# A change to a kernel

A Trainium2 kernel in raw Bass. Each change is traced through the code before it is run; then its result is given, and at the end why.

## The inputs

From the reference program:

~~~python
D_MODEL = 1024
BATCH = 1
SEQ = 512
DEPTH = 2
DEC_BATCH = 8
DEC_SEQ = 1
PAST_LEN = 4096
PAGE_SIZE = 128
N_EVEN = (DEPTH + 1) // 2
N_ODD = DEPTH // 2
D_POOL = D_MODEL // 2
POOL_WINDOWS = (2, 4, 8, 16)
N_POOL_GROUPS = len(POOL_WINDOWS)
POOL_GROUP_DIM = D_POOL // N_POOL_GROUPS
POOL_HIST = max(POOL_WINDOWS) - 1
D_CONV = D_MODEL // 2
CONV_WIDTH = 3
CONV_HIST = CONV_WIDTH - 1
D_IN_EVEN = D_POOL + 3 * D_CONV
D_SGU = D_MODEL
CHUNK = 128
N_SGU_HEADS = 8
SGU_HEAD_DIM = D_SGU // N_SGU_HEADS
N_GROUPS = 4
EXPERTS_PER_GROUP = 4
N_EXPERTS = N_GROUPS * EXPERTS_PER_GROUP
TOP_K = 2
D_EXPERT = 512
EPS = 1e-6
kernel_name = "hybrid_pool_conv_sgu_hmoe_step"
_drawn_inputs = setup_inputs
def setup_inputs(seed: int = 0) -> dict:
    key = jax.random.key(seed)
    ks = jax.random.split(key, 24)
    f32 = jnp.float32
    def nrm(k, shape, scale):
        return jax.random.normal(k, shape, f32) * scale
    return {
        "x_prompt": nrm(ks[0], (BATCH, SEQ, D_MODEL), 1.0),
        "x_sample": nrm(ks[1], (DEC_BATCH, DEC_SEQ, D_MODEL), 1.0),
        "state_pool": nrm(ks[2], (N_EVEN, DEC_BATCH, POOL_HIST, D_POOL), 1.0),
        "state_conv": nrm(ks[3], (N_EVEN, DEC_BATCH, CONV_HIST, D_CONV), 1.0),
        "norm_mix": 1.0 + nrm(ks[4], (DEPTH, D_MODEL), 0.05),
        "w_in_even": nrm(ks[5], (N_EVEN, D_MODEL, D_IN_EVEN), D_MODEL ** -0.5),
        "w_pool": nrm(ks[6], (N_EVEN, N_POOL_GROUPS, POOL_GROUP_DIM, POOL_GROUP_DIM), POOL_GROUP_DIM ** -0.5),
        "pool_scale": 1.0 + nrm(ks[7], (N_EVEN, D_POOL), 0.1),
        "conv_w": nrm(ks[8], (N_EVEN, CONV_WIDTH, D_CONV), CONV_WIDTH ** -0.5),
        "w_out_even": nrm(ks[9], (N_EVEN, D_POOL + D_CONV, D_MODEL), (D_POOL + D_CONV) ** -0.5),
        "w_in_odd": nrm(ks[10], (N_ODD, D_MODEL, 2 * D_SGU), D_MODEL ** -0.5),
        "sgu_norm": 1.0 + nrm(ks[11], (N_ODD, D_SGU), 0.05),
        "w_sgu": nrm(ks[12], (N_ODD, N_SGU_HEADS, CHUNK, CHUNK), CHUNK ** -0.5),
        "b_sgu": 1.0 + nrm(ks[13], (N_ODD, N_SGU_HEADS, CHUNK), 0.1),
        "w_out_odd": nrm(ks[14], (N_ODD, D_SGU, D_MODEL), D_SGU ** -0.5),
        "norm_ffn": 1.0 + nrm(ks[15], (DEPTH, D_MODEL), 0.05),
        "w_router_group": nrm(ks[16], (DEPTH, D_MODEL, N_GROUPS), D_MODEL ** -0.5),
        "b_router_group": nrm(ks[17], (DEPTH, N_GROUPS), 0.01),
        "w_router_expert": nrm(ks[18], (DEPTH, D_MODEL, N_EXPERTS), D_MODEL ** -0.5),
        "b_router_expert": nrm(ks[19], (DEPTH, N_EXPERTS), 0.01),
        "w_gate": nrm(ks[20], (DEPTH, N_EXPERTS, D_MODEL, D_EXPERT), D_MODEL ** -0.5),
        "w_up": nrm(ks[21], (DEPTH, N_EXPERTS, D_MODEL, D_EXPERT), D_MODEL ** -0.5),
        "w_down": nrm(ks[22], (DEPTH, N_EXPERTS, D_EXPERT, D_MODEL), D_EXPERT ** -0.5),
        "norm_final": 1.0 + nrm(ks[23], (D_MODEL,), 0.05),
    }
def setup_inputs(seed=0):
    import zlib
    import numpy as np
    out = dict(_drawn_inputs(seed))
    spreads = {}
    factors = {'b_router_group': 6.733, 'b_router_expert': 4.366}
    for name, (base, spread) in spreads.items():
        noise = np.random.default_rng([zlib.crc32(name.encode()), seed]).standard_normal(out[name].shape)
        drawn = base * np.exp(spread * noise) if base else spread * noise
        out[name] = __import__('jax').numpy.asarray(drawn.astype(out[name].dtype))
    for name, factor in factors.items():
        out[name] = (out[name] * factor).astype(out[name].dtype)
    return out
~~~

## The kernel

This version passes the check below. Parts that the changes do not touch are left out, as marked.

~~~python
from contextlib import ExitStack
from functools import partial
import concourse.bass as bass
from concourse import mybir
F32 = mybir.dt.float32
F32R = mybir.dt.float32r
BF16 = mybir.dt.bfloat16
I32 = mybir.dt.int32
U32 = mybir.dt.uint32
ALU = mybir.AluOpType
ACT = mybir.ActivationFunctionType
AX_X = mybir.AxisListType.X
P = 128
D = 1024
# ... lines 15 to 18 left out
NT = 5
ROWS = [P, P, P, P, NS]
KC = D // P
NG, EPG = 4, 4
NE = NG * EPG
DE = 512
FC = DE // P
# ... lines 26 to 30 left out
GATE, UP, DOWN = range(3)
MAX_OVER = 8
MAX_BLOCKS = NE + MAX_OVER
TABLE = MAX_BLOCKS + 2
BIG = -3.0e38
def need(eng, sem, count):
    if isinstance(count, int) and count <= 0:
        return
    eng.wait_ge(sem, count)
# ... lines 40 to 48 left out
def trunk(nc, x_prompt, x_sample, state_pool, state_conv, norm_mix, w_in_even, w_pool, pool_scale,
# ... lines 50 to 52 left out
    with ExitStack() as ctx:
# ... lines 54 to 67 left out
        wbuf = [[full for full, _ in pair] for pair in wpair]
        wbuf_r = [[rounded for _, rounded in pair] for pair in wpair]
# ... lines 70 to 73 left out
        ident = sb("ident", [P, P])
# ... lines 75 to 96 left out
        rs = sb("rs", [P, 5, NT])
# ... lines 98 to 116 left out
        c16 = sb("c16", [P, 5, NE])
        zero16 = sb("zero16", [P, NE])
        over = prod[:, :, :, :].rearrange("p k t e -> p (k t) e")[:, 0:MAX_OVER, :]
        over2 = sb("over2", [P, MAX_OVER, NE])
# ... lines 121 to 125 left out
        eidx = sb("eidx", [P, NE])
# ... lines 127 to 131 left out
        table = sb("table", [P, 2 * TABLE + 1], I32)
# ... lines 133 to 142 left out
        rT = arena_a[:, 0:KC * T].rearrange("p (c t) -> p c t", c=KC)
        xg = [arena_a[:, k * D:(k + 1) * D] for k in range(2)]
        xT_flat = [arena_a_r[:, k:k + D] for k in (2048, 3072)]
        xT_parts = [v.rearrange("p (c s) -> p c s", c=KC) for v in xT_flat]
        act_g = arena_a[:, 4096:4608]
# ... lines 148 to 153 stand in the diff
        hT_lo = arena_b_r[:, :].rearrange("p (c t) -> p c t", c=KC)
        hT_hi = wbuf_r[0][1][:, :].rearrange("p (c t) -> p c t", c=KC)
        pT_r = arena_a_r[:, :].rearrange("p (m t) -> p m t", m=16)
        pT_hi = [[pT_r[:, 12 + c if c < 4 else 4 + c, :] for c in range(KC)],
                 [hT_lo[:, c, :] for c in range(KC)]]
        b_bc = arena_a[:, 8 * T + 2048:8 * T + 3072].rearrange("p (h t) -> p h t", h=NH)
        xs = arena_c[:, :].rearrange("p (j d) -> p j d", j=NT)
# ... lines 161 to 169 left out
        ps = ctx.enter_context(nc.psum_tensor("ps", [P, 8, 512], F32))
# ... lines 171 to 178 left out
        ld_w = [[[sem(f"ld_w{l}{k}{p}") for p in range(2)] for k in range(3)] for l in range(2)]
# ... lines 180 to 194 left out
        wo_done, x_upd = sem("wo_done"), sem("x_upd")
# ... lines 196 to 202 left out
        moe = []
        for l in range(2):
            moe.append({k: sem(f"m{l}_{k}") for k in (
                "onehot", "id_mm", "ids_f", "ids", "xT_mm", "xT_hi", "xT_lo", "h1_mm", "silu", "h3_mm", "hid", "hT_mm", "hT_hi", "hT_lo",
                "gate_hi", "gate_lo", "up_hi", "up_lo", "down_hi", "down_lo",
                "y_mm", "y_out")})
            moe[l]["turn"] = sem(f"m{l}_turn")
            moe[l]["ld_x"] = [sem(f"m{l}_ld_x{p}") for p in range(2)]
            moe[l]["st_y"] = [sem(f"m{l}_st_y{p}") for p in range(2)]
        ld_y = [sem(f"ld_y{j}") for j in range(NT)]
        y_add, results_in = sem("y_add"), sem("results_in")
# ... lines 214 to 216 left out
        quarter_buf = [wbuf[0][0], wbuf[1][0], wbuf[0][0], wbuf[1][0]]
        quarter_lo = [wbuf_r[0][0], wbuf_r[1][0], wbuf_r[0][0], wbuf_r[1][0]]
        chunk_hi = wbuf_r[1][1][:, :].rearrange("p (m c n) -> p m c n", m=4, c=KC)
        half_buf = [wbuf[2][0], wbuf[2][1]]
        half_lo = [wbuf_r[2][0], wbuf_r[2][1]]
        half_hi = [wbuf_r[0][0], wbuf_r[1][1]]
        OUT_ORDER = [[0, 4, 1, 5, 2, 6, 3, 7], list(range(KC))]
# ... lines 224 to 228 left out
        def tok(j):
            return slice(j * P, j * P + ROWS[j])
        def in_cols(w, q):
            return w[0].rearrange("(c p) n -> p c n", p=P)[:, :, q * 512:(q + 1) * 512]
        def as_kn(buf, k):
            return buf[:, 0:4096].rearrange("p (c n) -> p c n", c=k)
        def chunk_of(buf, m):
            return as_kn(buf, KC)[:, :, m * P:(m + 1) * P]
        def piece_of(buf, p):
# ... lines 238 to 246 stand in the diff
        def run_blocks(eng, l, body):
            eng.wait_ge(table_ok, l + 1)
            pairs = load_pairs(eng)
            for b in range(3):
                body(b, b % 2, b, False)
            with eng.Fori(2, pairs) as i:
                body(2 * i - 1, 1, i, False)
                body(2 * i, 0, i, False)
            body(2 * pairs - 1, 1, pairs, True)
            return pairs
        def before_same(b, par, i):
            return b // 2 if isinstance(b, int) else (i - 1 if par == 1 else i)
        def half_up(b, i):
            return (b + 1) // 2 if isinstance(b, int) else i
        def ring_slot(kind, par, g):
# ... lines 262 to 267 stand in the diff
        def small_loads(sp):
            sp.dma_start(raw_hist, state_pool[0].rearrange("b t c -> (b t) c")).then_inc(ld_hist, 16)
            sp.dma_start(raw_chist, state_conv[0].rearrange("b t c -> (b t) c")).then_inc(ld_hist, 16)
            sp.dma_start(raw_ws, w_sgu[0].rearrange("h t s -> t h s")).then_inc(ld_ws, 16)
            sp.dma_start(wpool_sb[:, :, :], w_pool[0].rearrange("g c d -> c g d")).then_inc(ld_small, 16)
            for l in range(2):
                sp.dma_start(wr[:, l, :, 0:NG], w_rg[l].rearrange("(c p) e -> p c e", p=P)).then_inc(ld_small, 16)
                sp.dma_start(wr[:, l, :, NG:], w_re[l].rearrange("(c p) e -> p c e", p=P)).then_inc(ld_small, 16)
            sp.dma_start(br[:, :, 0:NG], b_rg.partition_broadcast(P)).then_inc(ld_small, 16)
            sp.dma_start(br[:, :, NG:], b_re.partition_broadcast(P)).then_inc(ld_small, 16)
            sp.dma_start(w00[:, :], w_sgu[0, :, 0, 0:1].rearrange("h a -> (h a)").partition_broadcast(NS),
                          allow_slow_non_contiguous=True).then_inc(ld_small, 16)
        @block.sync
        def _(sp):
            xp = x_prompt[0].rearrange("(j p) d -> j p d", p=P)
            for j in range(NT):
                src = xp[j] if j < 4 else x_sample.rearrange("b s d -> (b s) d")
                sp.dma_start(x[0:ROWS[j], j, :], src).then_inc(ld_x[j], 16)
            def projections(l, w_in, w_out):
# ... lines 287 to 298 stand in the diff
                for h in range(2):
                    if l == 1:
                        sp.wait_ge(moe[0]["y_mm"], 4 * pairs - 2 + 2 * h)
                    sp.dma_start(as_kn(half_buf[h], KC),
                                 w_out[0].rearrange("(c p) n -> p c n", p=P)[:, :, h * 512:(h + 1) * 512]
                                 ).then_inc(ld_out[h], 16)
                for n in range(2, 4):
# ... lines 306 to 339 stand in the diff
            projections(1, w_in_odd, w_out_odd)
            experts_of(1)
            yp = y_prompt[0].rearrange("(j p) d -> j p d", p=P)
            for j in range(NT):
                if j < BY_POOL:
                    sp.wait_ge(fin_pool, j + 1)
                else:
                    sp.wait_ge(fin_done, j - BY_POOL + 1)
                dst = yp[j] if j < 4 else y_sample.rearrange("b s d -> (b s) d")
                sp.dma_start(dst, x[0:ROWS[j], j, :]).then_inc(fin_st, 16)
            sp.wait_ge(fin_st, 16 * NT)
            sp.wait_ge(out_st, 16 * 6)
            sp.wait_ge(state_st, 32)
        @block.gpsimd
        def _(pool):
            step = Chain(pool, const_step)
            step(pool.memset(ident[:, :], 0.0))
            step(pool.affine_select(out=ident[:, :], in_=ident[:, :], compare_op=ALU.not_equal, fill=1.0,
# ... lines 358 to 370 left out
            pool.iota(eidx[:, :], [[1, NE]], base=0, channel_multiplier=0, **flt)
# ... lines 372 to 397 left out
            for l in range(2):
                m = moe[l]
# ... lines 400 to 411 left out
                def gather_rows(b, par):
                    pool.wait_ge(m["ids"], b + 1)
                    if not isinstance(b, int):
                        pool.sem_inc(m["turn"], 1)
                    pool.indirect_dma_start(
                        out=xg[par], out_offset=None, in_=xrows[:, :],
                        in_offset=bass.IndirectOffsetOnAxis(ap=ids[:, par:par + 1], axis=0)
# ... lines 419 to 424 left out
                def body(b, par, i, last):
# ... lines 426 to 428 left out
                    if isinstance(b, int) and b == 0:
                        return
                    pool.wait_ge(m["y_out"], b)
# ... lines 432 to 438 stand in the diff
                pool.wait_ge(m["st_y"][1], 16 * pairs)
                pool.wait_ge(m["ld_x"][0], 16 * pairs + 16)
# ... lines 441 to 443 left out
                for j in range(NT):
                    for k in range(2):
# ... lines 446 to 448 left out
                        pool.indirect_dma_start(
                            out=yg[q % 8][0:ROWS[j], :], out_offset=None, in_=yrows[:, :],
                            in_offset=bass.IndirectOffsetOnAxis(ap=slots[0:ROWS[j], k, j:j + 1],
# ... lines 452 to 457 left out
                if l == 0:
                    for j in range(NT):
                        pool.wait_ge(tile_hi, NT + j + 1)
                        pool.tensor_tensor(hT_lo[:, :, tok(j)], hT[:, :, tok(j)], hT_hi[:, :, tok(j)].bitcast(F32),
                                           ALU.subtract).then_inc(tile_lo, 1)
        @block.tensor
        def _(pe):
            def transpose_tile(ph, j, src, first_bank):
                for c in range(KC):
                    last = pe.transpose(ps[:, first_bank + c // 4, (c % 4) * P:(c % 4) * P + ROWS[j]],
                                        src[0:ROWS[j], c * P:(c + 1) * P], ident[0:ROWS[j], 0:ROWS[j]])
                return last
            def normed_tile(ph, j):
                n = NT * ph + j
                if ph % 2:
                    pe.wait_ge(x_upd, NT * (ph // 2) + j + 1)
# ... lines 474 to 479 left out
                transpose_tile(ph, j, (xs, x)[ph % 2][:, j, :], 4 + 2 * (j % 2)).then_inc(tr_done, 1)
            def split_product(out, stationary, moving, chunks=range(KC), before=None, opens=True, closes=True):
                terms = [(k, a, b) for k in chunks for a, b in ((0, 0), (0, 1), (1, 0))]
                for i, (k, a, b) in enumerate(terms):
                    if before and i % 3 == 0:
                        before(i // 3)
                    last = pe.matmul(out, stationary[a](k), moving[b](k), start=(opens and i == 0),
                                     stop=(closes and i == len(terms) - 1))
                return last
# ... lines 489 to 513 left out
            def project_out(l, ready):
                for j in range(NT):
                    ready(j)
                    pair = 2 * (j % 2)
                    need(pe, x_upd, NT * l + j - 1 if j >= 2 else 0)
                    for h in range(2):
                        last = split_product(ps[0:ROWS[j], pair + h, :],
                                             (lambda k: pT_hi[l][k][:, tok(j)], lambda k: pT_r[:, k, tok(j)]),
                                             (lambda k: as_kn(half_hi[h], KC)[:, k, :],
                                              lambda k: as_kn(half_lo[h], KC)[:, k, :]),
                                             OUT_ORDER[l], partial(chunk_ready, l, h) if j == 0 else None)
                    last.then_inc(wo_done, 1)
# ... lines 526 to 532 left out
            def router(l, j):
# ... lines 534 to 536 left out
                need(pe, lg_done, NT * l + j)
                for k in range(KC):
                    last = pe.matmul(ps[0:ROWS[j], (4, 6)[j % 2], 0:NG + NE], rT[:, k, tok(j)],
                                     wr[:, l, k, :], start=(k == 0), stop=(k == KC - 1))
                last.then_inc(lg_mm, 1)
            def ranks(l):
                pe.wait_ge(rank_in, l + 1)
                for j in range(NT):
                    for i in range(j + 1):
                        pe.matmul(ps[:, 4, j * NE:(j + 1) * NE], ones_b[:, :] if i < j else before_b[:, :],
                                  pairs_b[:, i, :], start=(i == 0), stop=(i == j), skip_group_check=True)
                for i in range(NT):
                    last = pe.matmul(ps[:, 5, 0:NE], ones_b[:, :], pairs_b[:, i, :], start=(i == 0), stop=(i == NT - 1))
                last.then_inc(rank_mm, 1)
            def experts_blocks(l):
                m = moe[l]
                def rows_T(b, par):
# ... lines 554 to 567 stand in the diff
                                      range(4 * g, 4 * g + 4), opens=(g == 0), closes=(g == 1)).then_inc(done, 1)
                def gate(b, par):
                    first_product(GATE, b, par, m["h1_mm"])
                def up(b, par):
                    first_product(UP, b, par, m["h3_mm"])
                def hidden_T(b):
# ... lines 574 to 597 stand in the diff
                    for j in range(NT):
                        last = pe.matmul(ps[:, 7, 4 * par:4 * par + 2], onehot[:, par, j, :], tok_id[:, j, :],
# ... lines 600 to 605 left out
                def body(b, par, i, last):
                    nonlocal before_x
                    first = isinstance(b, int) and b == 0
                    pe.wait_ge(m["xT_lo"], b + 1)
                    need(pe, m["silu"], b)
                    gate(b, par)
                    if not first:
                        hidden_T(b - 1)
                    if not last:
                        numbers(b + 2, par)
                    need(pe, m["hid"], b)
                    up(b, par)
                    if not last:
# ... lines 619 to 628 stand in the diff
                nv = NV if c < 4 else 5
                last = pe.transpose(ps[:, 0, c * NV:c * NV + nv], raw_vec[0:nv, c * P:(c + 1) * P],
                                    ident[0:nv, 0:nv])
            last.then_inc(vec_t, 1)
            def extra0(n):
                if n == 2:
# ... lines 635 to 637 left out
                    for g in range(4):
                        pe.transpose(ps[:, 4, g * NS * PH:(g + 1) * NS * PH], raw_hist[:, g * P:(g + 1) * P],
                                     ident[0:NS * PH, 0:NS * PH])
                    for g in range(4):
                        last = pe.transpose(ps[:, 5, g * NS * CH:(g + 1) * NS * CH],
                                            raw_chist[:, g * P:(g + 1) * P], ident[0:NS * CH, 0:NS * CH])
                    last.then_inc(vec_t, 1)
                if n == 6:
                    pe.wait_ge(ld_ws, 16)
                    for h in range(NH):
                        last = pe.transpose(ps[:, 6 + h // 4, (h % 4) * P:(h % 4 + 1) * P],
                                            raw_ws[:, h, :], ident[:, :])
                    last.then_inc(vec_t, 1)
                if n == 20:
                    pe.wait_ge(z_done, 4)
                    for g in range(4):
                        last = pe.transpose(ps[0:CH + NS, 4, g * P:(g + 1) * P],
                                            pT[:, 12 + g, SEQ - CH:T], ident[:, :])
                    last.then_inc(ost_t, 1)
                if n in POOL_AFTER:
# ... lines 658 to 664 left out
                    need(pe, ya_done, g - 1)
# ... lines 666 to 713 left out
        def _(act):
# ... lines 715 to 719 left out
            def root(ph, j, src):
                n = NT * ph + j
                r = slice(0, ROWS[j])
                act.activation(junk[r, :], src, ACT.Square, accum_out=ss[r, ph, j:j + 1]).then_inc(sq_done, 1)
# ... lines 724 to 735 left out
            def hi_tile(l, j):
                ph = 2 * l
                act.wait_ge(ev_d, NT * ph + j + 1)
                act.wait_ge(ev_a, NT * ph + j + 1)
                act.copy(hT_hi[:, :, tok(j)], hT[:, :, tok(j)]).then_inc(tile_hi, 1)
            def hi_chunk(l, c):
                q, m = c // 4, c % 4
                act.wait_ge(ld_in[q], 16 * (l + 1))
                act.copy(chunk_hi[:, m, :, :], chunk_of(quarter_buf[q], m)).then_inc(w_hi, 1)
            def hi_piece(l, h, p):
                act.wait_ge(ld_out[h], 16 * (l + 1))
                act.copy(piece_of(half_hi[h], p), piece_of(half_buf[h], p)).then_inc(wo_hi[h], 1)
# ... lines 748 to 754 left out
            def convolved_hi(g):
                act.wait_ge(yb_done, g + 1)
                act.copy(pT_hi[0][4 + g], pT[:, 4 + g, :]).then_inc(p_hi, 1)
            def take_projection(l, func):
                for n, (q, m, part) in enumerate(PRODUCTS):
# ... lines 760 to 770 left out
                    if l == 0 and n == 22:
                        act.wait_ge(ost_t, 1)
                        act.copy(ost_z, ps[0:CH + NS, 4, :]).then_inc(ost_e, 1)
                    if l == 0 and n == 26:
                        act.wait_ge(ost_t, 2)
                        act.copy(ost_u, ps[0:PH + NS, 5, :]).then_inc(ost_e, 1)
# ... lines 777 to 786 left out
            def v_square(j):
                r = slice(0, ROWS[j])
                act.wait_ge(v_cp, j + 1)
                need(act, v_sq, j)
                act.activation(junk[r, :], xs[r, j, :], ACT.Square, accum_out=ss[r, 4, j:j + 1]).then_inc(v_sq, 1)
            def exponentials(l):
                act.wait_ge(ex_in, l + 1)
                act.activation(ex[:, :, :], ex[:, :, :], ACT.Exp).then_inc(ex_out, 1)
            def experts_blocks(l):
                m = moe[l]
# ... lines 797 to 828 stand in the diff
                    hi_up(0, 0, 1, g)
                def body(b, par, i, last):
                    first = isinstance(b, int) and b == 0
# ... lines 832 to 834 left out
                    act.wait_ge(m["h1_mm"], 2 * b + 2)
                    need(act, m["hid"], b)
                    act.activation(act_g, ps[:, 0, :], ACT.Silu).then_inc(m["silu"], 1)
                    if not first:
                        hidden_hi(b - 1)
                        hi_down(b - 1, 1 - par, n, 1)
                    if not last:
                        hi_gate(b + 1, 1 - par, n + 1, 0)
# ... lines 843 to 857 stand in the diff
            act.wait_ge(consts, 1)
            fetch_root_table()
# ... lines 860 to 868 left out
            for l in range(2):
# ... lines 870 to 877 left out
                else:
                    for n, (c0, c1, j) in enumerate(MIXED):
                        act.wait_ge(mix_done, n + 1)
                        act.copy(hT_lo[:, c0:c1, tok(j)], pT[:, c0:c1, tok(j)]).then_inc(p_hi, 1)
                    act.wait_ge(vn_done, NT)
                    act.dma_start(v_p[0, 0], xs[:, 3, :]).then_inc(out_st, 16)
                    act.dma_start(v_s[0].rearrange("b s d -> (b s) d"), xs[0:NS, 4, :]).then_inc(out_st, 16)
                ph = 2 * l + 1
                fetch_root_table()
                for j in range(NT):
                    act.wait_ge(x_upd, NT * l + j + 1)
                    root(ph, j, x[0:ROWS[j], j, :])
# ... lines 890 to 896 stand in the diff
                    for c in range(4):
                        hi_chunk(1, c)
# ... lines 899 to 907 left out
            for j in range(NT):
                r = slice(0, ROWS[j])
# ... lines 910 to 914 left out
                if 1 <= j <= BY_POOL:
                    act.wait_ge(fin_rs, j)
                    act.activation(x[:, j - 1, :], x[:, j - 1, :], ACT.Copy, scale=rs[:, 4, j - 1:j]
                                   ).then_inc(fin_scaled, 1)
        @block.vector
        def _(dve):
            step = Chain(dve, dve_step)
            def scale_rows(ph, j):
                n = NT * ph + j
                r = slice(0, ROWS[j])
                dve.wait_ge(rt_done, n + 1)
                dve.reciprocal(rs[r, ph, j:j + 1], rt[r, ph, j:j + 1]).then_inc(rc_done, 1)
                dve.wait_ge(rc_done, n + 1)
                if ph % 2 == 0:
                    dve.tensor_scalar(xs[r, j, :], x[r, j, :], rs[r, ph, j:j + 1], None, ALU.mult
# ... lines 930 to 938 stand in the diff
                return vecT[:, 0:4, row:row + 1].to_broadcast([P, 4, n])
            def evacuate(ph, j, dst):
                n = NT * ph + j
                row = (0, 2, 1, 3)[ph]
                dve.wait_ge(tr_done, n + 1)
                src = ps[:, 4 + 2 * (j % 2), :].rearrange("p (c t) -> p c t", c=4)[:, :, 0:ROWS[j]]
                dve.tensor_tensor(dst[:, 0:4, tok(j)], src, gain(row, ROWS[j]), ALU.mult).then_inc(ev_d, 1)
            def bc(ap, shape):
                return ap.to_broadcast(shape)
            def first_best(src, top, onehot):
                s = [P, 5 * NT, 4]
                step(dve.tensor_reduce(top, src, AX_X, ALU.max))
                step(dve.tensor_tensor(eq[:, :, :], src, bc(top.unsqueeze(2), s), ALU.is_equal))
# ... lines 952 to 954 left out
            def one_hot(l, b, par, e=None):
                m = moe[l]
                need(dve, m["id_mm"], b - 1)
# ... lines 958 to 960 left out
                else:
                    first = table_f[:, bass.ds(TABLE + b, 1)]
                dve.scalar_tensor_tensor(out=onehot[:, par, :, :], in0=bc(rank1[:, :, bass.ds(e, 1)], s),
                                         scalar=first, in1=bc(count1[:, :].unsqueeze(1), s),
                                         op0=ALU.subtract, op1=ALU.is_equal).then_inc(m["onehot"], 1)
            def token_numbers(l, b, par):
                m = moe[l]
                dve.wait_ge(m["id_mm"], b + 1)
                need(dve, m["xT_mm"], b - 1)
# ... lines 970 to 972 left out
                dve.tensor_copy(ids[:, par:par + 1], ids_f[:, par:par + 1]).then_inc(m["ids"], 1)
            def rows_T(l, b):
# ... lines 975 to 980 stand in the diff
                first_best(lg[:, :, :].rearrange("p t (a j) -> p (t a) j", j=4), best[:, 0, :], flat[0])
                step.aside(dve.tensor_tensor(goh[:, :, :], oh[:, 0, :, 0, :],
# ... lines 983 to 1000 left out
                cnt = ps[:, 5, 0:NE]
                rank = ps[:, 4, 0:NT * NE].rearrange("p (t e) -> p t e", t=NT)
                sE = [P, NT, NE]
                s2 = [P, 2, NT, NE]
                step(dve.scalar_tensor_tensor(out=rank1[:, :, :], in0=rank, scalar=1.0, in1=pairs_b[:, :, :],
                                              op0=ALU.add, op1=ALU.mult))
                th = over[:, 0:4, :].rearrange("p a e -> p (a e)").rearrange("p (e a) -> p e a", e=NE)
                step(dve.tensor_tensor(th, bc(cnt.unsqueeze(2), [P, NE, 4]),
                                       bc(thr[:, :].unsqueeze(1), [P, NE, 4]), ALU.is_gt))
                one_hot(l, 0, 0)
                one_hot(l, 1, 1)
# ... lines 1012 to 1017 stand in the diff
                sO = [P, MAX_OVER, NE]
                jb = bc(jidx[:, :].unsqueeze(2), sO)
# ... lines 1020 to 1023 left out
                step(dve.tensor_reduce(table_f[:, NE:NE + MAX_OVER], over2[:, :, :], AX_X, ALU.add))
# ... lines 1025 to 1030 left out
                step(dve.tensor_scalar(table_f[:, TABLE + NE:TABLE + MAX_BLOCKS], o8[:, 3, :], float(P), None,
                                       ALU.mult))
                step(dve.tensor_tensor(o8[:, 0, 0:4], bc(ocs[:, NE - 1:NE], [P, 4]), thr2[:, :], ALU.is_gt))
                step(dve.tensor_reduce(table_f[:, 2 * TABLE:], o8[:, 0, 0:4], AX_X, ALU.add))
# ... lines 1035 to 1040 stand in the diff
                yr = rows[:, :, :]
                step(dve.tensor_scalar(yr, rank1[:, :, :], float(P), None, ALU.is_le))
                step(dve.tensor_tensor(yr, yr, bc(dlt.unsqueeze(1), sE), ALU.mult))
# ... lines 1044 to 1055 left out
                step(dve.tensor_scalar(both, e2, 1.0, None, ALU.add))
                step(dve.reciprocal(share, both))
                step(dve.tensor_tensor(gates[:, 0, :], top, share, ALU.mult))
# ... lines 1059 to 1078 stand in the diff
                        one_hot(l, b + 3, 1 - par, e)
                    dve.wait_ge(m["silu"], b + 1)
                    dve.wait_ge(m["h3_mm"], 2 * b + 2)
# ... lines 1082 to 1100 stand in the diff
                for k in range(2):
                    n = 2 * NT * l + 2 * j + k
# ... lines 1103 to 1107 left out
            def add_projection(l, j):
                r = slice(0, ROWS[j])
                dve.wait_ge(wo_done, NT * l + j + 1)
                dve.tensor_tensor(x[r, j, :], x[r, j, :], bank2(2 * (j % 2))[r, :], ALU.add).then_inc(x_upd, 1)
            def logits(l, j):
                r = slice(0, ROWS[j])
                dve.wait_ge(lg_mm, NT * l + j + 1)
                dve.scalar_tensor_tensor(out=lg[r, j, :], in0=ps[r, (4, 6)[j % 2], 0:NG + NE],
                                         scalar=rs[r, 2 * l + 1, j:j + 1], in1=br[r, l, :],
                                         op0=ALU.mult, op1=ALU.add).then_inc(lg_done, 1)
            def after_projection(l):
                ph = 2 * l + 1
                for j in range(NT):
                    add_projection(l, j)
                    if j >= 1:
                        evacuate(ph, j - 1, rT)
                    if j >= 2:
                        logits(l, j - 2)
                    if j == NT - 1:
                        evacuate(ph, j, rT)
                    scale_rows(ph, j)
# ... lines 1129 to 1132 left out
            def low(value_r, value, hi, done):
                dve.tensor_tensor(value_r, value, hi.bitcast(F32), ALU.subtract).then_inc(done, 1)
            def lo_tile(l, j):
                dve.wait_ge(tile_hi, NT * l + j + 1)
                low(hT_lo[:, :, tok(j)], hT[:, :, tok(j)], hT_hi[:, :, tok(j)], tile_lo)
# ... lines 1138 to 1248 left out
            for j in range(NT):
# ... lines 1250 to 1252 left out
                dve.tensor_copy(xs[r, j, :], bank2(4 + 2 * (j % 2))[r, :]).then_inc(v_cp, 1)
# ... lines 1254 to 1294 left out
            def finish(j):
                r = slice(0, ROWS[j])
                dve.wait_ge(v_rt, 1 + j + 1)
                if j < BY_POOL:
                    dve.reciprocal(rs[r, 4, j:j + 1], rt[r, 4, j:j + 1]).then_inc(fin_rs, 1)
# ... lines 1300 to 1330 left out
~~~

## The check

Each version is built for the chip and then run in the instruction-level simulator with its race detector on. The run must end, and the outputs must be finite and agree with the reference within bounds. A version can fail by a data race, a semaphore race, a deadlock, NaN or inf, wrong values, a read of memory that it has not written, or a refusal by the build. The simulator fills memory that was never written with NaN and refuses most reads of bytes that still belong to an earlier tile.

## Change 1, to the kernel above

~~~diff
--- before.py
+++ after.py
@@ -148,6 +148,8 @@
         hid = arena_a[:, 4608:5120]
         hidT_flat = [arena_a_r[:, k:k + DE] for k in (5120, 5632)]
         hidT_parts = [v.rearrange("p (c s) -> p c s", c=FC) for v in hidT_flat]
+        hidT_last_flat = [v[:, 0:DE] for v in xT_flat]
+        hidT_last = [v.rearrange("p (c s) -> p c s", c=FC) for v in hidT_last_flat]
         yg = [arena_a[:, k * D:(k + 1) * D] for k in range(8)]
         hT = arena_b[:, :].rearrange("p (c t) -> p c t", c=KC)
         yo = [arena_b[:, k * D:(k + 1) * D] for k in range(2)]
@@ -238,9 +240,7 @@
             return as_kn(buf, KC)[:, 2 * p:2 * p + 2, :]
         def after_products(c):
             return 2 * c - 4
-        def expert_view(w, l):
-            return w[l].rearrange("e (c p) n -> e p c n", p=P)
-        experts = [[expert_view(w, l) for w in (w_gate, w_up, w_down)] for l in range(2)]
+        experts = [[w[l].rearrange("e (p c) n -> e p c n", p=P) for w in (w_gate, w_up, w_down)] for l in range(2)]
         def load_pairs(eng):
             return NE // 2 + eng.value_load(table[0:1, 2 * TABLE:2 * TABLE + 1], min_val=0,
                                             max_val=MAX_OVER // 2)
@@ -262,6 +262,8 @@
             return ring[(g if par == 1 else 2 + g) if kind == GATE else
                         (2 + g if par == 1 else g) if kind == UP else
                         (g if par == 1 else 2 + g)]
+        ebuf = [wbuf[GATE][::-1], wbuf[UP], wbuf[DOWN]]
+        ebuf_r = [wbuf_r[GATE][::-1], wbuf_r[UP], wbuf_r[DOWN]]
         def group_of(buf, g):
             return buf[:, g * GROUP:(g + 1) * GROUP]
         block = ctx.enter_context(nc.Block())
@@ -287,12 +289,15 @@
                 def quarter(n):
                     sp.dma_start(as_kn(quarter_buf[n], KC), in_cols(w_in, QUARTERS[l][n])
                                  ).then_inc(ld_in[n], 16)
-                for n in range(2):
-                    if l == 1:
-                        sp.wait_ge(moe[0][("h1_mm", "h3_mm")[n]], 4 * pairs - 2)
-                    quarter(n)
-                    if l == 0 and n == 0:
-                        small_loads(sp)
+                if l == 0:
+                    quarter(0)
+                    small_loads(sp)
+                    quarter(1)
+                else:
+                    sp.wait_ge(moe[0]["h1_mm"], 4 * pairs)
+                    quarter(0)
+                    sp.wait_ge(moe[0]["h3_mm"], 4 * pairs - 2)
+                    quarter(1)
                 if l == 1:
                     for j in range(NT):
                         sp.wait_ge(ld_y[j], 32)
@@ -306,34 +311,45 @@
                     sp.wait_ge(mm_done, 32 * l + 8 * (n - 1))
                     quarter(n)
             def load_weights(l, k, par, src):
-                sp.dma_start(as_kn(wbuf[k][par], KC if k < 2 else FC), src).then_inc(ld_w[l][k][par], 16)
+                sp.dma_start(as_kn(ebuf[k][par], KC if k < 2 else FC), src).then_inc(ld_w[l][k][par], 16)
             def experts_of(l):
                 m = moe[l]
                 sp.wait_ge(mm_done, 32 * (l + 1))
-                load_weights(l, 1, 0, experts[l][1][0])
-                load_weights(l, 0, 1, experts[l][0][1])
+                load_weights(l, GATE, 0, experts[l][GATE][0])
+                load_weights(l, UP, 0, experts[l][UP][0])
                 def store_tokens(j):
                     sp.wait_ge(xs_done, NT * (2 * l + 1) + j + 1)
                     sp.dma_start(xrows[j * P:j * P + ROWS[j], :], xs[0:ROWS[j], j, :]).then_inc(xs_st, 16)
                 for j in range(NT - 1):
                     store_tokens(j)
                 sp.wait_ge(wo_done, NT * (l + 1))
-                load_weights(l, 0, 0, experts[l][0][0])
+                load_weights(l, GATE, 1, experts[l][GATE][1])
                 store_tokens(NT - 1)
-                load_weights(l, 2, 0, experts[l][2][0])
+                load_weights(l, DOWN, 0, experts[l][DOWN][0])
                 sp.wait_ge(m["ld_x"][1], 16)
-                load_weights(l, 1, 1, experts[l][1][1])
-                load_weights(l, 2, 1, experts[l][2][1])
+                load_weights(l, UP, 1, experts[l][UP][1])
+                load_weights(l, DOWN, 1, experts[l][DOWN][1])
                 sp.wait_ge(table_ok, l + 1)
                 pairs = load_pairs(sp)
-                with sp.Fori(1, pairs) as i:
-                    for par in range(2):
-                        b = 2 * i + par
-                        e = sp.value_load(table[0:1, bass.ds(b, 1)], min_val=0, max_val=NE - 1)
-                        for k, used in enumerate(("h1_mm", "h3_mm", "y_mm")):
-                            sp.wait_ge(m[used], 2 * b - 2)
-                            load_weights(l, k, par, experts[l][k][bass.ds(e, 1)].rearrange(
-                                "a p c n -> (a p) c n"))
+                def of_block(k, b):
+                    e = sp.value_load(table[0:1, bass.ds(b, 1)], min_val=0, max_val=NE - 1)
+                    return experts[l][k][bass.ds(e, 1)].rearrange("a p c n -> (a p) c n")
+                def next_weights(b, par):
+                    sp.wait_ge(m["h1_mm"], 2 * b - 2)
+                    load_weights(l, GATE, par, of_block(GATE, b))
+                    sp.wait_ge(m["h3_mm"], 2 * b - 2)
+                    load_weights(l, UP, par, of_block(UP, b))
+                    if not (isinstance(b, int) and b == 2):
+                        last_product(b - 1, 1 - par)
+                def last_product(b, par):
+                    sp.wait_ge(m["y_mm"], 2 * b - 2)
+                    load_weights(l, DOWN, par, of_block(DOWN, b))
+                next_weights(2, 0)
+                with sp.Fori(2, pairs) as i:
+                    next_weights(2 * i - 1, 1)
+                    next_weights(2 * i, 0)
+                next_weights(2 * pairs - 1, 1)
+                last_product(2 * pairs - 1, 1)
                 return pairs
             projections(0, w_in_even, w_out_even)
             pairs = experts_of(0)
@@ -432,7 +448,7 @@
                     pool.dma_start(yrows[bass.ds((b - 1) * P, P), :], yo[1 - par]
                                    ).then_inc(m["st_y"][1 - par], 16)
                 pairs = run_blocks(pool, l, body)
-                pool.wait_ge(m["y_out"], 2 * pairs)
+                pool.wait_ge(m["y_out"], 2 * pairs + 1)
                 pool.dma_start(yrows[bass.ds((2 * pairs - 1) * P, P), :], yo[1]
                                ).then_inc(m["st_y"][1], 16)
                 pool.wait_ge(m["st_y"][0], 16 * pairs)
@@ -554,14 +570,14 @@
                     pe.wait_ge(m["ld_x"][par], 16 * (before_x + 1))
                     for c in range(KC):
                         last = pe.transpose(ps[:, 5 + c // 4, (c % 4) * P:(c % 4 + 1) * P],
-                                            xg[par][:, c * P:(c + 1) * P], ident[:, :])
+                                            xg[par].rearrange("s (p c) -> s c p", c=KC)[:, c, :], ident[:, :])
                     last.then_inc(m["xT_mm"], 1)
                 def first_product(kind, b, par, done):
                     lo = m["gate_lo" if kind == GATE else "up_lo"]
                     for g in range(2):
                         pe.wait_ge(lo, 2 * b + g + 1)
                         parts = [v.rearrange("p (c n) -> p c n", c=4)
-                                 for v in (ring_slot(kind, par, g), group_of(wbuf_r[kind][par], g))]
+                                 for v in (ring_slot(kind, par, g), group_of(ebuf_r[kind][par], g))]
                         split_product(ps[:, kind, :],
                                       (lambda k: xT_parts[0][:, k, :], lambda k: xT_parts[1][:, k, :]),
                                       (lambda k: parts[0][:, k - 4 * g, :], lambda k: parts[1][:, k - 4 * g, :]),
@@ -574,24 +590,33 @@
                     need(pe, m["hid"], b + 1)
                     need(pe, m["hT_lo"], b)
                     for c in range(FC):
-                        last = pe.transpose(ps[:, 4, c * P:(c + 1) * P], hid[:, c * P:(c + 1) * P], ident[:, :])
+                        last = pe.transpose(ps[:, 4, c * P:(c + 1) * P],
+                                            hid.rearrange("s (p c) -> s c p", c=FC)[:, c, :], ident[:, :])
                     last.then_inc(m["hT_mm"], 1)
-                def down(b, par):
+                def down_group(b, par, g, hid_T, bank):
+                    need(pe, m["down_lo"], 2 * b + g + 1)
+                    parts = [v.rearrange("p (c n) -> p c n", c=2)
+                             for v in (ring_slot(DOWN, 1 - par, g), group_of(ebuf_r[DOWN][par], g))]
+                    for k in (2 * g, 2 * g + 1):
+                        for h in range(2):
+                            cols = slice(h * 512, (h + 1) * 512)
+                            last = split_product(
+                                ps[:, bank + h, :],
+                                (lambda k: hid_T[0][:, k, :], lambda k: hid_T[1][:, k, :]),
+                                (lambda k: parts[0][:, k - 2 * g, cols], lambda k: parts[1][:, k - 2 * g, cols]),
+                                range(k, k + 1), opens=(k == 0), closes=(k == FC - 1))
+                    last.then_inc(m["y_mm"], 1)
+                def down(b, par, between=None):
                     need(pe, m["hT_lo"], b + 1)
                     need(pe, m["y_out"], b)
+                    down_group(b, par, 0, hidT_parts, 2)
+                    if between:
+                        between()
+                    down_group(b, par, 1, hidT_parts, 2)
+                def down_last(b):
+                    pe.wait_ge(m["hT_lo"], b + 1)
                     for g in range(2):
-                        need(pe, m["down_lo"], 2 * b + g + 1)
-                        parts = [v.rearrange("p (c n) -> p c n", c=2)
-                                 for v in (ring_slot(DOWN, 1 - par, g), group_of(wbuf_r[DOWN][par], g))]
-                        for k in (2 * g, 2 * g + 1):
-                            for h in range(2):
-                                cols = slice(h * 512, (h + 1) * 512)
-                                last = split_product(
-                                    ps[:, 2 + h, :],
-                                    (lambda k: hidT_parts[0][:, k, :], lambda k: hidT_parts[1][:, k, :]),
-                                    (lambda k: parts[0][:, k - 2 * g, cols], lambda k: parts[1][:, k - 2 * g, cols]),
-                                    range(k, k + 1), opens=(k == 0), closes=(k == FC - 1))
-                        last.then_inc(m["y_mm"], 1)
+                        down_group(b, 1, g, hidT_last, 0)
                 def numbers(b, par):
                     pe.wait_ge(m["onehot"], b + 1)
                     need(pe, m["ids_f"], b)
@@ -619,10 +644,9 @@
                         before_x = (b + 1) // 2 if isinstance(b, int) else i
                         rows_T(b + 1, 1 - par)
                     if not first:
-                        down(b - 1, 1 - par)
+                        down(b - 1, 1 - par, partial(hidden_T, b) if last else None)
                 pairs = run_blocks(pe, l, body)
-                hidden_T(2 * pairs - 1)
-                down(2 * pairs - 1, 1)
+                down_last(2 * pairs - 1)
             pe.wait_ge(consts, 1)
             pe.wait_ge(ld_vec, 16 * 5)
             for c in range(KC):
@@ -797,32 +821,41 @@
                 def rows_T(b):
                     need(act, m["xT_mm"], b + 1)
                     act.copy(xT_flat[0], bank2(5)).then_inc(m["xT_hi"], 1)
-                def hidden_hi(b):
+                def hidden_hi(b, last=False):
                     act.wait_ge(m["hT_mm"], b + 1)
-                    need(act, m["y_mm"], 2 * b)
-                    act.copy(hidT_flat[0], ps[:, 4, :]).then_inc(m["hT_hi"], 1)
+                    if last:
+                        act.wait_ge(m["h3_mm"], 2 * b + 2)
+                    else:
+                        need(act, m["y_mm"], 2 * b)
+                    act.copy((hidT_last_flat if last else hidT_flat)[0], ps[:, 4, :]).then_inc(m["hT_hi"], 1)
                 def result(b, par, stored):
                     act.wait_ge(m["y_mm"], 2 * b + 2)
                     need(act, m["st_y"][par], 16 * stored)
                     act.copy(yo[par], bank2(2)).then_inc(m["y_out"], 1)
+                def last_result(b, stored):
+                    act.wait_ge(m["y_mm"], 2 * b + 2)
+                    act.wait_ge(m["st_y"][1], 16 * stored)
+                    act.copy(yo[1][:, 0:512], ps[:, 0, :]).then_inc(m["y_out"], 1)
                 def hi_gate(b, par, n, g):
                     act.wait_ge(ld_w[l][GATE][par], 16 * n)
                     need(act, m["h3_mm"], 2 * b - 1 + g)
-                    act.copy(ring_slot(GATE, par, g), group_of(wbuf[GATE][par], g)).then_inc(m["gate_hi"], 1)
+                    act.copy(ring_slot(GATE, par, g), group_of(ebuf[GATE][par], g)).then_inc(m["gate_hi"], 1)
                 def hi_up(b, par, n, g):
                     act.wait_ge(ld_w[l][UP][par], 16 * n)
                     need(act, m["y_mm"], 2 * b - 3 + g)
-                    act.copy(ring_slot(UP, par, g), group_of(wbuf[UP][par], g)).then_inc(m["up_hi"], 1)
+                    act.copy(ring_slot(UP, par, g), group_of(ebuf[UP][par], g)).then_inc(m["up_hi"], 1)
                 def hi_down(b, par, n, g):
                     act.wait_ge(ld_w[l][DOWN][par], 16 * n)
                     act.wait_ge(m["h1_mm"], 2 * b + 3 + g)
-                    act.copy(ring_slot(DOWN, 1 - par, g), group_of(wbuf[DOWN][par], g)).then_inc(m["down_hi"], 1)
-                def hi_down_last(b, g):
-                    act.wait_ge(ld_w[l][DOWN][1], 16 * pairs)
-                    act.wait_ge(m["h1_mm"], 2 * b + 2)
-                    act.copy(ring_slot(DOWN, 0, g), group_of(wbuf[DOWN][1], g)).then_inc(m["down_hi"], 1)
+                    act.copy(ring_slot(DOWN, 1 - par, g), group_of(ebuf[DOWN][par], g)).then_inc(m["down_hi"], 1)
+                def hi_down_last(b, n, g):
+                    act.wait_ge(ld_w[l][DOWN][1], 16 * n)
+                    act.wait_ge(m["h3_mm"], 2 * b + 1 + g)
+                    act.copy(ring_slot(DOWN, 0, g), group_of(ebuf[DOWN][1], g)).then_inc(m["down_hi"], 1)
+                act.wait_ge(wo_done, NT * (l + 1))
                 for g in range(2):
                     hi_gate(0, 0, 1, g)
+                exponentials(l)
                 act.wait_ge(xs_st, 16 * NT * (l + 1))
                 rows_T(0)
                 for g in range(2):
@@ -843,15 +876,16 @@
                         hi_gate(b + 1, 1 - par, n + 1, 1)
                         rows_T(b + 1)
                         hi_up(b + 1, 1 - par, n + 1, 0)
+                    if last:
+                        for g in range(2):
+                            hi_down_last(b, n, g)
+                        hidden_hi(b, last=True)
                     if not first:
                         result(b - 1, 1 - par, (b - 1) // 2 if isinstance(b, int) else i - 1)
                     if not last:
                         hi_up(b + 1, 1 - par, n + 1, 1)
                 pairs = run_blocks(act, l, body)
-                for g in range(2):
-                    hi_down_last(2 * pairs - 1, g)
-                hidden_hi(2 * pairs - 1)
-                result(2 * pairs - 1, 1, pairs - 1)
+                last_result(2 * pairs - 1, pairs - 1)
             tables = Chain(act, table_in)
             def fetch_root_table():
                 tables(act.activation(root_eps[:, :], eps[:, :], ACT.Sqrt))
@@ -890,7 +924,6 @@
                     if j >= 1:
                         evacuate(ph, j - 1, rT)
                 evacuate(ph, NT - 1, rT)
-                exponentials(l)
                 experts_blocks(l)
                 if l == 0:
                     fetch_root_table()
@@ -930,9 +963,7 @@
                                       ).then_inc(xs_done, 1)
                     return
                 dve.wait_ge(ld_gffn, 16 * (ph // 2 + 1))
-                dve.scalar_tensor_tensor(out=xs[r, j, :],
-                                         in0=x[r, j, :],
-                                         scalar=rs[r, ph, j:j + 1],
+                dve.scalar_tensor_tensor(out=xs[r, j, :], in0=x[r, j, :], scalar=rs[r, ph, j:j + 1],
                                          in1=g_ffn[r, :],
                                          op0=ALU.mult, op1=ALU.mult).then_inc(xs_done, 1)
             def gain(row, n):
@@ -975,6 +1006,12 @@
                 m = moe[l]
                 dve.wait_ge(m["xT_hi"], b + 1)
                 low(xT_flat[1], bank2(5), xT_flat[0], m["xT_lo"])
+            def lo_group(l, kind, b, par, g):
+                m = moe[l]
+                hi, lo = (("gate_hi", "gate_lo"), ("up_hi", "up_lo"), ("down_hi", "down_lo"))[kind]
+                dve.wait_ge(m[hi], 2 * b + g + 1)
+                low(group_of(ebuf_r[kind][par], g), group_of(ebuf[kind][par], g),
+                    ring_slot(kind, 1 - par if kind == DOWN else par, g), m[lo])
             def route(l):
                 s16 = [P, NT, NG, EPG]
                 flat = [oh[:, k, :, :, :].rearrange("p t a j -> p (t a) j") for k in range(2)]
@@ -1012,6 +1049,7 @@
                 token_numbers(l, 0, 0)
                 token_numbers(l, 1, 1)
                 one_hot(l, 2, 0)
+                lo_group(l, GATE, 0, 0, 0)
                 step(dve.tensor_reduce(ov, th, AX_X, ALU.add))
                 step(dve.tensor_tensor_scan(ocs, ov, zero16[:, :], 0.0, ALU.add, ALU.add))
                 step(dve.tensor_tensor(oex, ocs, ov, ALU.subtract))
@@ -1035,6 +1073,9 @@
                 step(dve.tensor_copy(table_f[:, 0:NE], eidx[:, :]))
                 dve.tensor_copy(table[:, :], table_f[:, :]).then_inc(table_ok, 1)
                 rows_T(l, 0)
+                lo_group(l, GATE, 0, 0, 1)
+                for g in range(2):
+                    lo_group(l, UP, 0, 0, g)
                 step(dve.tensor_scalar(big, oex, float(NE - 1), float(P), ALU.add, ALU.mult))
                 step(dve.scalar_tensor_tensor(out=dlt, in0=eidx[:, :], scalar=float(P), in1=big,
                                               op0=ALU.mult, op1=ALU.subtract))
@@ -1059,20 +1100,19 @@
                 step(dve.tensor_tensor(gates[:, 1, :], gates[:, 0, :], e2, ALU.mult))
             def experts_blocks(l):
                 m = moe[l]
-                def hidden_lo(b):
+                def hidden_lo(b, parts=hidT_flat):
                     dve.wait_ge(m["hT_hi"], b + 1)
-                    low(hidT_flat[1], ps[:, 4, :], hidT_flat[0], m["hT_lo"])
-                def lo_group(kind, b, par, g):
-                    hi, lo = (("gate_hi", "gate_lo"), ("up_hi", "up_lo"), ("down_hi", "down_lo"))[kind]
-                    dve.wait_ge(m[hi], 2 * b + g + 1)
-                    low(group_of(wbuf_r[kind][par], g), group_of(wbuf[kind][par], g),
-                        ring_slot(kind, 1 - par if kind == DOWN else par, g), m[lo])
+                    low(parts[1], ps[:, 4, :], parts[0], m["hT_lo"])
+                def last_result(b, stored):
+                    dve.wait_ge(m["y_mm"], 2 * b + 2)
+                    dve.wait_ge(m["st_y"][1], 16 * stored)
+                    dve.tensor_copy(yo[1][:, 512:1024], ps[:, 1, :]).then_inc(m["y_out"], 1)
                 def body(b, par, i, last):
                     first = isinstance(b, int) and b == 0
                     if not first:
-                        lo_group(DOWN, b - 1, 1 - par, 0)
+                        lo_group(l, DOWN, b - 1, 1 - par, 0)
                         hidden_lo(b - 1)
-                        lo_group(DOWN, b - 1, 1 - par, 1)
+                        lo_group(l, DOWN, b - 1, 1 - par, 1)
                     if not last:
                         token_numbers(l, b + 2, par)
                         e = dve.value_load(table[0:1, bass.ds(b + 3, 1)], min_val=0, max_val=NE - 1)
@@ -1082,19 +1122,16 @@
                     need(dve, m["hT_mm"], b)
                     dve.tensor_tensor(hid, act_g, ps[:, 1, :], ALU.mult).then_inc(m["hid"], 1)
                     if not last:
-                        lo_group(GATE, b + 1, 1 - par, 0)
+                        lo_group(l, GATE, b + 1, 1 - par, 0)
                         rows_T(l, b + 1)
-                        lo_group(GATE, b + 1, 1 - par, 1)
-                        lo_group(UP, b + 1, 1 - par, 0)
-                        lo_group(UP, b + 1, 1 - par, 1)
-                for g in range(2):
-                    lo_group(GATE, 0, 0, g)
-                for g in range(2):
-                    lo_group(UP, 0, 0, g)
+                        lo_group(l, GATE, b + 1, 1 - par, 1)
+                        lo_group(l, UP, b + 1, 1 - par, 0)
+                        lo_group(l, UP, b + 1, 1 - par, 1)
                 pairs = run_blocks(dve, l, body)
-                for g in range(2):
-                    lo_group(DOWN, 2 * pairs - 1, 1, g)
-                hidden_lo(2 * pairs - 1)
+                lo_group(l, DOWN, 2 * pairs - 1, 1, 0)
+                hidden_lo(2 * pairs - 1, hidT_last_flat)
+                lo_group(l, DOWN, 2 * pairs - 1, 1, 1)
+                last_result(2 * pairs - 1, pairs - 1)
             def combine(l, j):
                 r = slice(0, ROWS[j])
                 dve.wait_ge(ld_y[j], 32 * (l + 1))
~~~

### Trace

1. Hunks in order.
- `hidT_last_flat`, `hidT_last`: the first 512 columns of each `xT_flat` half, arena_a 2048..2559 and 3072..3583.
- `experts`: row split changes from `(c p)` to `(p c)`.
- `ebuf`, `ebuf_r`: the two GATE buffers are swapped; par 0 is `wbuf[0][1]`, par 1 is `wbuf[0][0]`.
- `projections`: `quarter(0)` in layer 1 waits for `h1_mm` 4*pairs.
- `experts_of`: loads split per kind, DOWN one block later.
- Pool: final wait on `y_out` becomes 2*pairs+1.
- PE: transposes read strided columns; `down_group`, `down_last` into banks 0 and 1; the last `hidden_T` sits inside `down`.
- ACT: `hidden_hi(last)`, `last_result`, `hi_down_last`, and `exponentials` moved after `hi_gate(0)`.
- DVE: `lo_group` lifted out and block 0's groups moved into `route`; its own `last_result`; one call reformatted.

2. Layout. Gate/up chunk c on partition p now holds weight row 8p+c. `xg[par].rearrange("s (p c) -> s c p", c=KC)[:, c, :]` picks column 8p+c, and the transpose puts it on partition p. For `w_down` the row is 4p+c, and `hid` is picked with c=FC, also 4p+c. The contraction pairs equal indices. The free-dimension stride is 8 or 4 elements from partition dim 0, a legal operand. The values agree.

3. First loads. GATE 0 enters `wbuf[0][1]`, which was `hT_hi`, after `mm_done` 32(l+1), when the input products have read it. UP 0 enters `wbuf[1][0]`, a quarter buffer, under the same wait. GATE 1 enters `wbuf[0][0]`, which is `half_hi[0]`, after `wo_done`. UP 1 enters `half_hi[1]`, later still. Each follows its last reader.

4. SP refill. `next_weights(2, 0)`: `h1_mm` 2 and `h3_mm` 2, block 0 finished with both. Trip i=2: block 3 waits for 4 and 4, then `last_product(2, 0)` waits for `y_mm` 2, block 0's down. Next comes block 4 with 6 and 6, then DOWN 3 on `y_mm` 4. Tail: block 2p-1 (p = pairs) waits for 4p-4, block 2p-3; DOWN 2p-2 waits for 4p-6; DOWN 2p-1 waits for 4p-4. Can SP block PE? down(b-1) follows up(b), and DOWN b-1 is issued after UP b with only down(b-3) required. No cycle forms.

5. Ring slots. Par 1 has GATE in 0,1 and UP in 2,3; its DOWN is called with `1 - par`, giving 2,3. `hi_down_last` therefore overwrites the last block's UP copies. `act.wait_ge(m["h3_mm"], 2 * b + 1 + g)` is exactly up(b) group g complete. PE had waited for DVE's lo group before that product, so DVE's read is finished as well. Line 832-834, which sets `n`, is left out; the use `hi_down(b - 1, 1 - par, n, 1)` requires n=pairs in the last body, the needed DOWN count.

6. Prologue. `hi_gate(0)` writes slots 2 and 3 before the `xs_st` wait, as formerly. The definition of `ring` is left out; the new `wo_done` wait is in any case implied by the preceding evacuation. Does moving `exponentials` stall DVE? ACT first needs only GATE 0, which SP issues after `mm_done`. DVE's `lo_group(l, GATE, 0, 0, 0)` waits for a count ACT supplies before Exp. UP lo groups in `route` follow `table_ok` and the token ids, so the gathers, `xs_st` and SP can progress. No loop appears.

7. Last block on PE, b=2p-1. It runs gate(b), hidden_T(b-1), up(b), down(b-1) group 0, hidden_T(b), down(b-1) group 1, down_last(b). Group 0 needs `y_out` 2p-2, supplied by ACT in the preceding body. hidden_T(b) needs `hid` 2p; DVE issues that after `h3_mm` 4p, already reached. Bank 4 was released by `hT_lo` b. Banks 0 and 1 were last read by silu(b) and the hid multiply, and `hid` b+1 orders both before down_last. No PSUM collision there.

8. `hidT_last` lies over xT. ACT waits `h3_mm` 2b+2 before writing the first half; DVE writes the second after `hT_hi` b+1. Both follow the last reader of xT, up(b). `yg` overwrites this only after the y stores. This overlay is ordered.

9. Layer 1 reuse. `wbuf[0][0]` was par 1, last read at `h1_mm` 4p, the new count. `wbuf[1][0]` was UP par 0, `h3_mm` 4p-2. Later `hi_chunk` writes `wbuf_r[1][1]`; ACT has passed `h3_mm` 4p in `hi_down_last`. These are sound.

10. `y_out`. ACT's `result(b, ...)` adds 1 for each of blocks 0..2p-2, so 2p-1. `last_result` on ACT and on DVE add one each: 2p+1, which is Pool's final wait. But Pool's last body also runs `pool.wait_ge(m["y_out"], b)` with b=2p-1, then stores `yo[0]`. That count is meant to be ACT's `result(2p-2)`. May DVE's increment arrive first?

11. DVE's last increment waits for `y_mm` 4p and `st_y[1]` 16(p-1). The `y_mm` count comes from down_last(b), which waits for `hT_lo` 2p and `down_lo` 4p. Those need ACT's `hi_down_last` and `hidden_hi(b, last=True)`, both issued before `result(b - 1, ...)`. down_last writes banks 0 and 1, so it never waits for `y_out` 2p-1. `st_y[1]` 16(p-1) is the store of block 2p-3, issued in Pool's body 2p-2. None of these passes through `result(2p-2)` or Pool's wait for 2p-1.

12. Count by hand for p=8. After block 13's result `y_out` is 14. Pool waits for 15. ACT may still be copying banks 2 and 3 into `yo[0]` when DVE completes the second half of block 15 and raises `y_out` to 15. Pool would then store an unfinished `yo[0]`. Under usual timing ACT's one copy beats 24 matmuls, so the numbers would probably be right, but no semaphore establishes it. Before the change ACT alone raised `y_out`, so its queue order made each count mean one block.

13. PE's waits on `y_out` do not share this: the last is 2p-2, passed before down_last can raise `y_mm` to 4p. Pool's 2p+1 wait needs all increments and is unambiguous.

14. Forecast: layout, buffers, ring, banks and progress hold. The one fault found is Pool's wait for 2p-1 on `y_out`, which either ACT's result of block 2p-2 or DVE's half of block 2p-1 can meet. A detector that checks ordering and not mere timing should report it as a semaphore race in layer 0, before any value is wrong. The residual doubt is whether the detector examines this intermediate count.

Verdict before the run: it fails with a semaphore race (chance of passing: 27 in 100).

### Result

The version failed with a semaphore race.

~~~text
SemaphoreRace: DVE (I-7091) increments semaphore 207:m0_y_out from 16 to 17 and is not ordered after Pool (I-7860)'s wait for it >= 15, which can be met by Activation (I-5748) (incremented it to 15) and also by this update: on hardware the wait may pass after either.
~~~

## Trying a fix

Steps 10 to 12 found this: Pool's wait for `m0_y_out` >= 15 is meant for Activation's I-5748, yet DVE's I-7091 (16 to 17) is unordered with it. DVE's `last_result` must follow that fifteenth increment; waiting there for `b` supplies this without another semaphore.

~~~diff
--- before.py
+++ after.py
@@ -1107,4 +1107,5 @@
                     dve.wait_ge(m["y_mm"], 2 * b + 2)
                     dve.wait_ge(m["st_y"][1], 16 * stored)
+                    dve.wait_ge(m["y_out"], b)
                     dve.tensor_copy(yo[1][:, 512:1024], ps[:, 1, :]).then_inc(m["y_out"], 1)
                 def body(b, par, i, last):
~~~

DVE's increment now follows ACT's result of block 2p-2, the one Pool's wait counts, so it cannot stand in for it. ACT's own next increment follows in queue order, and the total stays 2p+1. No cycle forms: ACT's result needs down(b-1) and an older store, while DVE has already issued every low half. The remaining risk is a second fault in the new tail that the race report hid. Chance of passing: 86 in 100.

The patched version passed the check.

The run confirms that the added wait removes the race and that the tail neither deadlocks nor gives wrong values; the patched version was not run on a chip. The patch cures the fault. It gives up one overlap: the DVE copy of its half can no longer run beside Activation's `result` of block 2p-2. A semaphore of its own for the DVE half, which Pool would wait for as well, would be another repair.

## Why change 1 failed

For a wait for at least a count, an increment that it did not count is safe when ordered after the wait or after the increments it counted; the message reports the first order missing, and step 11 shows no path for the second. Before the change only Activation raised `y_out`, in queue order, so Pool's wait for 2p-1 could pass only after its result of block 2p-2, and that wait protected `yo[0]`. A chip could store an unfinished `yo[0]`: the Trainium skill's architecture overview says engines synchronize only through semaphores.

The trace in hindsight. The forecast before the change's run was right, and steps 10 and 11 decided it; both hold. Step 5 took `n` from a left-out line, step 6 noted that `ring` is not printed, and step 12's "the numbers would probably be right" is a timing guess, not run. The result settles step 14's doubt: the detector does examine the intermediate count. The patched version leaves the layout, buffer and overlay changes of steps 2 to 9 as they were and passes with them, though no run tested any of them alone.

To carry over. When a second engine begins to increment a semaphore that one engine raised alone, recheck every earlier wait on it, not only the final total: find what keeps the new increment behind each intermediate wait, or behind the increments that the wait counts.
